# SSD intra-chunk decay and gating path: causal masking, exponent and elementwise work moved between engines, with regrouped generator steps

A Trainium2 kernel in Tile, reviewed for correctness before it was run.

## The reference

~~~python
import jax, jax.numpy as jnp
from jax import lax
import numpy as np
D_MODEL = 2048
BATCH = 1
SEQ = 256
DEPTH = 1
CHUNK = 64
SB_HEADS = 16
SB_HEAD_DIM = 128
SB_WIDTH = SB_HEADS * SB_HEAD_DIM
SB_BLOCK = 128
SSD_EXPAND = 2
SSD_INNER = SSD_EXPAND * D_MODEL
SSD_HEAD_DIM = 64
SSD_HEADS = SSD_INNER // SSD_HEAD_DIM
SSD_GROUPS = 8
SSD_STATE = 128
SSD_CONV = 4
SSD_XBC = SSD_INNER + 2 * SSD_GROUPS * SSD_STATE
SSD_CHUNK = CHUNK
D_FF = 5632
FFN_CONV = 3
N_GATES = 2
SPLITS = (SB_WIDTH, SB_WIDTH, SB_WIDTH, SSD_INNER, SSD_XBC, SSD_HEADS, D_MODEL, D_MODEL)
N_IN = sum(SPLITS)
EPS = 1e-6
kernel_name = "hybrid_sb_ssd_convffn_block"
def rms_norm(x, g):
    xf = x.astype(jnp.float32)
    y = xf * lax.rsqrt(jnp.mean(xf * xf, axis=-1, keepdims=True) + EPS)
    return (y * g.astype(jnp.float32)).astype(x.dtype)
def causal_dwconv(x, w, b):
    k_len = w.shape[0]
    s = x.shape[1]
    xp = jnp.pad(x, ((0, 0), (k_len - 1, 0), (0, 0)))
    y = b
    for k in range(k_len):
        y = y + xp[:, k:k + s] * w[k]
    return y
def stick_breaking_attention(q, k, v):
    b, h, s, dh = q.shape
    nb = s // SB_BLOCK
    scale = dh ** -0.5
    q_blocks = q.reshape(b, h, nb, SB_BLOCK, dh).transpose(2, 0, 1, 3, 4)
    k_pos = jnp.arange(s)
    def block(args):
        q_blk, i = args
        z = jnp.einsum('bhqd,bhkd->bhqk', q_blk, k).astype(jnp.float32) * scale
        q_pos = i * SB_BLOCK + jnp.arange(SB_BLOCK)
        mask = k_pos[None, :] < q_pos[:, None]
        log_keep = jnp.where(mask, jax.nn.log_sigmoid(-z), 0.0)
        after = lax.cumsum(log_keep, axis=3, reverse=True) - log_keep
        w = jnp.where(mask, jnp.exp(jax.nn.log_sigmoid(z) + after), 0.0)
        return jnp.einsum('bhqk,bhkd->bhqd', w.astype(v.dtype), v)
    out = lax.map(block, (q_blocks, jnp.arange(nb)))
    return out.transpose(1, 2, 0, 3, 4).reshape(b, h, s, dh)
def ssd_scan(xh, dt, a, bm, cm):
    b, s, h, p = xh.shape
    g, n = bm.shape[-2:]
    hg = h // g
    nc, l = s // SSD_CHUNK, SSD_CHUNK
    x = (xh * dt[..., None]).reshape(b, nc, l, g, hg, p)
    la = (dt * a).astype(jnp.float32).reshape(b, nc, l, g, hg).transpose(0, 3, 4, 1, 2)
    cs = jnp.cumsum(la, axis=-1)
    bm = bm.reshape(b, nc, l, g, n)
    cm = cm.reshape(b, nc, l, g, n)
    causal = jnp.tril(jnp.ones((l, l), dtype=bool))
    seg = cs[..., :, None] - cs[..., None, :]
    decay = jnp.exp(jnp.where(causal, seg, -jnp.inf))
    cb = jnp.einsum('bclgn,bcsgn->bcgls', cm, bm)
    y_diag = jnp.einsum('bcgls,bghcls,bcsghp->bclghp', cb, decay, x)
    decay_to_end = jnp.exp(cs[..., -1:] - cs)
    states = jnp.einsum('bclgn,bghcl,bclghp->bcghpn', bm, decay_to_end, x)
    chunk_decay = jnp.exp(cs[..., -1])
    def step(carry, inp):
        st, dec = inp
        return carry * dec[..., None, None] + st, carry
    init = jnp.zeros((b, g, hg, p, n), dtype=states.dtype)
    _, prev = lax.scan(step, init, (states.transpose(1, 0, 2, 3, 4, 5), chunk_decay.transpose(3, 0, 1, 2)))
    prev = prev.transpose(1, 0, 2, 3, 4, 5)
    y_off = jnp.einsum('bclgn,bcghpn,bghcl->bclghp', cm, prev, jnp.exp(cs))
    return (y_diag + y_off).reshape(b, s, h, p).astype(xh.dtype)
def setup_inputs(seed: int = 0) -> dict:
    key = jax.random.key(seed)
    ks = jax.random.split(key, 24)
    nrm = lambda k, shape, scale: jax.random.normal(k, shape, jnp.float32) * scale
    gain = lambda k, dim: 1.0 + 0.05 * jax.random.normal(k, (DEPTH, dim), jnp.float32)
    dt0 = jnp.exp(jax.random.uniform(ks[5], (DEPTH, SSD_HEADS), jnp.float32, np.log(1e-3), np.log(1e-1)))
    return {
        "x": nrm(ks[0], (BATCH, SEQ, D_MODEL), 1.0),
        "norm_mix_pre": gain(ks[1], D_MODEL),
        "w_in": nrm(ks[2], (DEPTH, D_MODEL, N_IN), D_MODEL ** -0.5),
        "ssd_conv_w": nrm(ks[3], (DEPTH, SSD_CONV, SSD_XBC), SSD_CONV ** -0.5),
        "ssd_conv_b": nrm(ks[4], (DEPTH, SSD_XBC), 0.01),
        "dt_bias": dt0 + jnp.log(-jnp.expm1(-dt0)),
        "a_log": jnp.log(jax.random.uniform(ks[6], (DEPTH, SSD_HEADS), jnp.float32, 1.0, 16.0)),
        "d_skip": gain(ks[7], SSD_HEADS),
        "ssd_norm": gain(ks[8], SSD_INNER),
        "w_sb_proj": nrm(ks[9], (DEPTH, SB_WIDTH, D_MODEL), SB_WIDTH ** -0.5),
        "w_ssd_proj": nrm(ks[10], (DEPTH, SSD_INNER, D_MODEL), SSD_INNER ** -0.5),
        "w_out": nrm(ks[11], (DEPTH, D_MODEL, D_MODEL), D_MODEL ** -0.5),
        "norm_mix_post": gain(ks[12], D_MODEL),
        "norm_ffn_pre": gain(ks[13], D_MODEL),
        "w_up": nrm(ks[14], (DEPTH, D_MODEL, 2 * D_FF), D_MODEL ** -0.5),
        "ffn_conv_w": nrm(ks[15], (DEPTH, FFN_CONV, 2 * D_FF), FFN_CONV ** -0.5),
        "ffn_conv_b": nrm(ks[16], (DEPTH, 2 * D_FF), 0.01),
        "w_down": nrm(ks[17], (DEPTH, D_FF, D_MODEL), D_FF ** -0.5),
        "norm_ffn_post": gain(ks[18], D_MODEL),
    }
def reference(x, norm_mix_pre, w_in, ssd_conv_w, ssd_conv_b, dt_bias, a_log, d_skip, ssd_norm,
              w_sb_proj, w_ssd_proj, w_out, norm_mix_post, norm_ffn_pre, w_up, ffn_conv_w,
              ffn_conv_b, w_down, norm_ffn_post):
    b, s, _ = x.shape
    cuts = list(np.cumsum(SPLITS)[:-1])
    for i in range(DEPTH):
        h = rms_norm(x, norm_mix_pre[i])
        proj = h @ w_in[i]
        q, k, v, z, xbc, dt, g_sb, g_ssd = jnp.split(proj, cuts, axis=-1)
        to_heads = lambda t: t.reshape(b, s, SB_HEADS, SB_HEAD_DIM).transpose(0, 2, 1, 3)
        o_sb = stick_breaking_attention(to_heads(q), to_heads(k), to_heads(v))
        o_sb = o_sb.transpose(0, 2, 1, 3).reshape(b, s, SB_WIDTH)
        xbc = jax.nn.silu(causal_dwconv(xbc, ssd_conv_w[i], ssd_conv_b[i]))
        xs, bm, cm = jnp.split(xbc, [SSD_INNER, SSD_INNER + SSD_GROUPS * SSD_STATE], axis=-1)
        dt = jax.nn.softplus(dt + dt_bias[i])
        a = -jnp.exp(a_log[i])
        xh = xs.reshape(b, s, SSD_HEADS, SSD_HEAD_DIM)
        y = ssd_scan(xh, dt, a,
                     bm.reshape(b, s, SSD_GROUPS, SSD_STATE),
                     cm.reshape(b, s, SSD_GROUPS, SSD_STATE))
        y = (y + xh * d_skip[i][:, None]).reshape(b, s, SSD_INNER) * jax.nn.silu(z)
        y = rms_norm(y.reshape(b, s, SSD_GROUPS, SSD_INNER // SSD_GROUPS),
                     ssd_norm[i].reshape(SSD_GROUPS, SSD_INNER // SSD_GROUPS)).reshape(b, s, SSD_INNER)
        merged = (jax.nn.sigmoid(g_sb) * (o_sb @ w_sb_proj[i])
                  + jax.nn.sigmoid(g_ssd) * (y @ w_ssd_proj[i]))
        x = x + rms_norm(merged @ w_out[i], norm_mix_post[i])
        h = rms_norm(x, norm_ffn_pre[i])
        u = causal_dwconv(h @ w_up[i], ffn_conv_w[i], ffn_conv_b[i])
        gate, val = jnp.split(u, [D_FF], axis=-1)
        f = (jax.nn.gelu(gate, approximate=True) * val) @ w_down[i]
        x = x + rms_norm(f, norm_ffn_post[i])
    return x
_drawn_inputs = setup_inputs
def setup_inputs(seed=0):
    import zlib
    import numpy as np
    out = dict(_drawn_inputs(seed))
    spreads = {}
    factors = {'ssd_conv_b': 5.898, 'ffn_conv_b': 6.889}
    for name, (base, spread) in spreads.items():
        noise = np.random.default_rng([zlib.crc32(name.encode()), seed]).standard_normal(out[name].shape)
        drawn = base * np.exp(spread * noise) if base else spread * noise
        out[name] = __import__('jax').numpy.asarray(drawn.astype(out[name].dtype))
    for name, factor in factors.items():
        out[name] = (out[name] * factor).astype(out[name].dtype)
    return out
~~~

## The kernel before

This version passed the check below.

~~~python
from contextlib import ExitStack
import numpy as np
import concourse.bass as bass
import concourse.tile as tile
from concourse import mybir
from concourse.masks import make_identity
from concourse._compat import with_exitstack
F32 = mybir.dt.float32
F32R = mybir.dt.float32r
AF = mybir.ActivationFunctionType
ALU = mybir.AluOpType
AX = mybir.AxisListType
PSUM = bass.MemoryType.PSUM
P = 128
T = 256
KT = 16
GROUPS = 8
FF_T = 44
EPS = 1e-6
SCALE = 128 ** -0.5
C_CW = 0
C_CB = C_CW + 48 * 4
C_FW = C_CB + 48
C_FB = C_FW + 88 * 3
C_N = KT + C_FB + 88
LNEXP = "natural_log_exp_and_others"
ACT_DVE = {mybir.EngineType.Activation, mybir.EngineType.DVE}
WBUFS = 5
RBUFS = 5
@with_exitstack
def block_kernel(ctx, tc, xT, xN, wts, vecs, rows, hvec, dskip, gain, out):
    nc = tc.nc
    n_units = wts.shape[0]
    const = ctx.enter_context(tc.tile_pool(name="const", bufs=1))
    wraw = ctx.enter_context(tc.tile_pool(name="wraw", bufs=RBUFS))
    wspl = ctx.enter_context(tc.tile_pool(name="wspl", bufs=WBUFS))
    slots = ctx.enter_context(tc.tile_pool(name="slots", bufs=15))
    dram = ctx.enter_context(tc.tile_pool(name="dram", bufs=1, space=bass.MemoryType.DRAM))
    pmm = ctx.enter_context(tc.tile_pool(name="pmm", bufs=4, space=PSUM))
    work = ctx.enter_context(ExitStack())
    tmp = work.enter_context(tc.tile_pool(name="tmp_a", bufs=2))
    paux = work.enter_context(tc.tile_pool(name="paux_a", bufs=4, space=PSUM))
    def slot(dtype, shape, name):
        return slots.tile([P] + shape, dtype, tag="slot", name=name)
    def act_chunk(name):
        return slot(F32R, [4, 2, T], name)
    def split(hi, lo, src):
        nc.scalar.copy(hi, src)
        nc.vector.tensor_tensor(lo, src, hi.bitcast(F32), op=ALU.subtract)
    def lnexp():
        tc.keep_in_program_order(nc.scalar.preload_act_table_set(LNEXP))
    raw_t, spl_t = {}, {}
    state = {"u": 0, "at": 0}
    def load(u, parts=1):
        raw = wraw.tile([P, 1024], F32, tag="raw", name=f"raw{u}")
        n = 1024 // parts
        for i in range(parts):
            nc.sync.dma_start(raw[:, i * n:(i + 1) * n], wts[u][:, i * n:(i + 1) * n])
        raw_t[u] = raw
    def prep(parts=1):
        v = state["u"]
        state["u"] += 1
        if v not in raw_t:
            load(v)
        raw = raw_t.pop(v)
        hi = wspl.tile([P, 1024], F32R, tag="whi", name=f"whi{v}")
        lo = wspl.tile([P, 1024], F32R, tag="wlo", name=f"wlo{v}")
        spl_t[v] = (hi, lo)
        n = 1024 // parts
        for i in range(parts):
            w = slice(i * n, (i + 1) * n)
            split(hi[:, w], lo[:, w], raw[:, w])
            yield
    def unit(ahead=WBUFS - 2):
        u = state["at"]
        state["at"] += 1
        while state["u"] <= min(u + ahead, n_units - 1):
            for _ in prep():
                pass
        return spl_t.pop(u)
    def mm_bank(name):
        return pmm.tile([P, 512], F32, tag="mm", name=name)
    def feat_tile(ps, hi, lo, c, act, k, last):
        w = slice(c * P, (c + 1) * P)
        nc.tensor.matmul(ps, hi[:, w], act[:, k % 4, :, :].rearrange("p s t -> p (s t)"), start=(k == 0), stop=last)
        nc.tensor.matmul(ps[:, :T], lo[:, w], act[:, k % 4, 0, :], start=False, stop=last, skip_group_check=True)
    def feat_mm(acts, name):
        ps = mm_bank(name)
        for k in range(KT):
            if k % 8 == 0:
                hi, lo = unit()
            feat_tile(ps, hi, lo, k % 8, acts[k // 4], k, k == KT - 1)
        return ps
    def feat_mms(acts, pss):
        for kc in range(4):
            for i, ps in enumerate(pss):
                if i % 2 == 0:
                    hi, lo = unit()
                for k in range(4):
                    feat_tile(ps, hi, lo, 4 * (i % 2) + k, acts[kc], 4 * kc + k, 4 * kc + k == KT - 1)
    def feat_sum(ps, dst):
        nc.scalar.copy(dst, ps[:, T:])
        nc.vector.tensor_tensor(dst, dst, ps[:, :T], op=ALU.add)
    def tok_mm(acts, nk, name):
        pss = [mm_bank(f"{name}_{t}") for t in range(2)]
        for k in range(nk):
            if k % 2 == 0:
                hi, lo = unit()
            w = slice(k % 2 * 512, k % 2 * 512 + 512)
            for t in range(2):
                ah, al = (acts[k // 4][:, k % 4, s, t * P:(t + 1) * P] for s in range(2))
                nc.tensor.matmul(pss[t], ah, hi[:, w], start=(k == 0), stop=False)
                nc.tensor.matmul(pss[t], ah, lo[:, w], start=False, stop=False)
                nc.tensor.matmul(pss[t], al, hi[:, w], start=False, stop=(k == nk - 1))
            if k % 4 == 3:
                pump()
        return pss
    bg = []
    def pump():
        if bg:
            try:
                next(bg[0])
            except StopIteration:
                bg.pop(0)
    def drain():
        while bg:
            pump()
    gpre = const.tile([P, KT], F32, name="gpre")
    nc.scalar.dma_start(gpre, vecs[:, 0:KT])
    vec = const.tile([P, C_N - KT], F32, name="vec")
    a_ch, x_raw = [], []
    for c in range(4):
        xr = slot(F32, [4, T], f"x{c}")
        nc.sync.dma_start(xr, xT[:, 4 * c:4 * c + 4, :])
        for u in range(2 * c, min(2 * c + 2, RBUFS)):
            load(u, 2 if u == 0 else 1)
        x_raw.append(xr)
    nc.sync.dma_start(vec, vecs[:, KT:])
    hv = const.tile([64, 2], F32, name="hv")
    nc.sync.dma_start(hv, hvec)
    with tc.manual_schedule(engines=ACT_DVE):
        lnexp()
        for c in range(4):
            ac = act_chunk(f"a{c}")
            steps = prep(2 if c == 0 else 1)
            for j in range(4):
                g = gpre[:, 4 * c + j:4 * c + j + 1]
                nc.scalar.activation(ac[:, j, 0, :], x_raw[c][:, j, :], AF.Copy, scale=g)
                nc.vector.scalar_tensor_tensor(ac[:, j, 1, :], x_raw[c][:, j, :], g, ac[:, j, 0, :].bitcast(F32), op0=ALU.mult, op1=ALU.subtract)
                if j == 3 or c == 0 and j == 1:
                    next(steps)
            for _ in prep():
                pass
            a_ch.append(ac)
            sqc = slot(F32, [4 * T], f"xsq{c}")
            xf_c = x_raw[c].rearrange("p k t -> p (k t)")
            nc.gpsimd.tensor_tensor(sqc, xf_c, xf_c, op=ALU.mult)
            if c == 0:
                xsq = sqc
            else:
                nc.gpsimd.tensor_tensor(xsq, xsq, sqc, op=ALU.add)
    for n in (512, 256):
        nc.gpsimd.tensor_tensor(xsq[:, :n], xsq[:, :n], xsq[:, n:2 * n], op=ALU.add)
    dsk = const.tile([P, 64], F32, name="dsk")
    nc.gpsimd.dma_start(dsk, dskip.partition_broadcast(P))
    ident = const.tile([P, P], F32, name="ident")
    make_identity(nc, ident)
    ones = const.tile([P, P], F32, name="ones")
    nc.gpsimd.memset(ones, 1.0)
    def tri(name, src, base, cm, step, pool=const):
        t = pool.tile([P, P], F32, name=name, bufs=1)
        nc.gpsimd.affine_select(out=t, in_=src, pattern=[[step, P]], compare_op=ALU.is_ge, fill=0.0, base=base, channel_multiplier=cm)
        return t
    m_le = tri("m_le", ones, 0, -1, 1)
    m_gt = tri("m_gt", ones, -1, 1, -1)
    w_a = tri("w_a", m_le, -64, 1, 0, tmp)
    w_b = tri("w_b", m_gt, 63, -1, 0, tmp)
    m_cen = const.tile([P, P], F32, name="m_cen")
    nc.gpsimd.tensor_tensor(m_cen, w_a, w_b, op=ALU.subtract)
    rstd_bc = const.tile([P, T], F32, name="rstd_bc")
    rstd_tok = const.tile([P, 2], F32, name="rstd_tok")
    dt_tok = const.tile([P, 2, 64], F32, name="dt_tok")
    la_tok = const.tile([P, 2, 64], F32, name="la_tok")
    cs_tok = const.tile([P, 2, 64], F32, name="cs_tok")
    dec0 = const.tile([P, 64], F32, name="dec0")
    ecs1 = const.tile([P, 64], F32, name="ecs1")
    def rsqrt_mean(dst, src, n, name):
        v = tmp.tile([P, 2], F32, tag="rs_v", name=f"{name}_v")
        q = tmp.tile([P, 2], F32, tag="rs_q", name=f"{name}_q")
        nc.vector.tensor_scalar(v, src, 1.0 / n, EPS, op0=ALU.mult, op1=ALU.add)
        nc.scalar.activation(q, v, AF.Ln)
        nc.scalar.activation(dst, q, AF.Exp, scale=-0.5)
        nc.vector.tensor_tensor(q, dst, dst, op=ALU.mult)
        nc.vector.scalar_tensor_tensor(q, q, -0.5, v, op0=ALU.mult, op1=ALU.mult)
        nc.vector.scalar_tensor_tensor(dst, q, 1.5, dst, op0=ALU.add, op1=ALU.mult)
    def tok_to_bc(dst, src, pool, tag, name):
        dg = tmp.tile([P, T], F32, tag="diag", name=f"{name}_dg", bufs=1)
        ps = pool.tile([P, 512], F32, tag=tag, name=f"{name}_ps")
        for t in range(2):
            nc.vector.tensor_scalar(dg[:, t * P:(t + 1) * P], ident, src[:, t:t + 1], None, op0=ALU.mult)
        nc.tensor.matmul(ps[:, :T], ones, dg, start=True, stop=True)
        nc.vector.tensor_copy(dst, ps[:, :T])
    cs_dram = dram.tile([64, T], F32, name="cs_dram")
    dts = slot(F32, [8, T], "dts")
    def dt_work():
        z, az, e, s, s2, p, csT = (dts[:64, n, :] for n in range(7))
        nc.vector.tensor_tensor(z, z, rstd_bc[:64, :], op=ALU.mult)
        nc.vector.tensor_scalar(z, z, hv[:, 0:1], None, op0=ALU.add)
        nc.scalar.activation(az, z, AF.Abs)
        nc.scalar.activation(e, az, AF.Exp, scale=-1.0)
        na = tmp.tile([64, 1], F32, tag="dt_na", name="dt_na", bufs=1)
        tc.keep_in_program_order(nc.scalar.activation(na, hv[:, 1:2], AF.Exp))
        nc.vector.tensor_scalar(az, e, 2.0, None, op0=ALU.add)
        nc.vector.reciprocal(az, az)
        nc.vector.tensor_tensor(s, e, az, op=ALU.mult)
        nc.vector.tensor_tensor(s2, s, s, op=ALU.mult)
        nc.vector.tensor_scalar(p, s2, 1.0 / 17, None, op0=ALU.mult)
        for j in range(7, 0, -1):
            nc.vector.scalar_tensor_tensor(p, p, 1.0 / (2 * j + 1), s2, op0=ALU.add, op1=ALU.mult)
        nc.vector.scalar_tensor_tensor(p, p, 1.0, s, op0=ALU.add, op1=ALU.mult)
        nc.vector.tensor_scalar(z, z, 0.0, None, op0=ALU.max)
        nc.vector.scalar_tensor_tensor(z, p, 2.0, z, op0=ALU.mult, op1=ALU.add)
        nc.vector.tensor_scalar(e, z, na, -1.0, op0=ALU.mult, op1=ALU.mult)
        yield
        yield
        pt = paux.tile([P, 512], F32, tag="aux", name="dt_pt")
        for t in range(2):
            nc.tensor.transpose(pt[:, t * 64:t * 64 + 64], z[:, t * P:(t + 1) * P], ident[:64, :64])
            nc.tensor.transpose(pt[:, 128 + t * 64:192 + t * 64], e[:, t * P:(t + 1) * P], ident[:64, :64])
        nc.vector.tensor_copy(dt_tok, pt[:, 0:128].rearrange("p (t h) -> p t h", t=2))
        nc.vector.tensor_copy(la_tok, pt[:, 128:256].rearrange("p (t h) -> p t h", t=2))
        yield
        pc = paux.tile([P, 512], F32, tag="aux", name="dt_pc")
        for t in range(2):
            nc.tensor.matmul(pc[:64, t * P:(t + 1) * P], la_tok[:, t, :], m_cen, start=True, stop=True)
        nc.vector.tensor_copy(csT, pc[:64, :T])
        nc.gpsimd.dma_start(cs_dram, csT)
        pd = paux.tile([P, 512], F32, tag="aux", name="dt_pd")
        for t in range(2):
            nc.tensor.matmul(pd[:, t * 64:t * 64 + 64], m_cen, la_tok[:, t, :], start=True, stop=True)
        nc.tensor.matmul(pd[:, 128:192], m_gt, la_tok[:, 0, :], start=True, stop=True)
        nc.tensor.matmul(pd[:, 192:256], m_le, la_tok[:, 1, :], start=True, stop=True)
        nc.vector.tensor_copy(cs_tok, pd[:, 0:128].rearrange("p (t h) -> p t h", t=2))
        nc.scalar.activation(dec0, pd[:, 128:192], AF.Exp)
        nc.scalar.activation(ecs1, pd[:, 192:256], AF.Exp)
    y_ch = []
    def conv_in(ps, ti):
        raw = tmp.tile([P, T], F32, tag="cv_raw", name=f"cvr{ti}", bufs=3)
        feat_sum(ps, raw)
        return raw
    def conv_silu(raw, ti, dst):
        acc = tmp.tile([P, T], F32, tag="cv_acc", name=f"cva{ti}")
        w = lambda k: vec[:, C_CW + 4 * ti + k:C_CW + 4 * ti + k + 1]
        nc.vector.tensor_tensor(raw, raw, rstd_bc, op=ALU.mult)
        nc.scalar.activation(acc, raw, AF.Identity, scale=w(3), bias=vec[:, C_CB + ti:C_CB + ti + 1])
        for j in range(1, 4):
            nc.vector.scalar_tensor_tensor(acc[:, j:], raw[:, :T - j], w(3 - j), acc[:, j:], op0=ALU.mult, op1=ALU.add)
        nc.scalar.activation(dst, acc, AF.Silu)
    def bc_in(ap, n):
        return ap.unsqueeze(2).broadcast_to([P, ap.shape[1], n])
    def ssd_work(g, xf, bf, cf, xs, csb):
        h8 = slice(8 * g, 8 * g + 8)
        sz, xd = xs[:, 0], xs[:, 1]
        xw = slot(F32, [4, 512], f"xw{g}")
        mm = slot(F32, [2, 8, P], f"mm{g}")
        v3 = lambda ap: ap.rearrange("p (h d) -> p h d", h=8)
        for t in range(2):
            px = paux.tile([P, 512], F32, tag="aux", name=f"px{g}_{t}")
            for j in range(4):
                nc.tensor.transpose(px[:, j * P:(j + 1) * P], xf[j][:, t * P:(t + 1) * P], ident)
            nc.vector.tensor_tensor(v3(xw[:, t, :]), v3(px), bc_in(dt_tok[:, t, h8], 64), op=ALU.mult)
            nc.scalar.copy(xd[:, t, :], px)
            nc.gpsimd.tensor_tensor(v3(xd[:, t, :]), v3(xd[:, t, :]), bc_in(dsk[:, h8], 64), op=ALU.mult)
        nc.gpsimd.tensor_tensor(v3(xw[:, 2, :]), v3(xw[:, 0, :]), bc_in(dec0[:, h8], 64), op=ALU.mult)
        for t in range(2):
            nc.vector.tensor_tensor(mm[:, t, :, :], csb[:, :, t * P:(t + 1) * P], bc_in(cs_tok[:, t, h8], P), op=ALU.subtract)
            nc.gpsimd.affine_select(out=mm[:, t, :, :], in_=mm[:, t, :, :], pattern=[[0, 8], [1, P]], compare_op=ALU.is_ge,
                                    fill=-30000.0, base=0, channel_multiplier=-1)
        yield
        pcb = paux.tile([P, 512], F32, tag="aux", name=f"pcb{g}")
        nc.tensor.matmul(pcb[:, 0:256], bf[:, 0:P], cf, start=True, stop=True)
        nc.tensor.matmul(pcb[:, 256:384], bf[:, P:T], cf[:, P:T], start=True, stop=True)
        nc.scalar.copy(xw[:, 3, 0:P], pcb[:, P:T])
        lnexp()
        nc.scalar.activation(mm, mm, AF.Exp)
        for t in range(2):
            cb = pcb[:, 256 * t:256 * t + P].unsqueeze(1).broadcast_to([P, 8, P])
            nc.vector.tensor_tensor(mm[:, t, :, :], mm[:, t, :, :], cb, op=ALU.mult)
        yield
        po = paux.tile([P, 512], F32, tag="aux", name=f"po{g}")
        nc.tensor.matmul(po, xw[:, 3, 0:P], xw[:, 2, :], start=True, stop=True)
        cflat = csb.rearrange("p h l -> p (h l)")
        off, gn = cflat[:, 0:512], cflat[:, 512:1024]
        nc.gpsimd.dma_start(gn, gain[g].partition_broadcast(P))
        nc.vector.tensor_tensor(v3(off), v3(po), bc_in(ecs1[:, h8], 64), op=ALU.mult)
        nc.gpsimd.tensor_tensor(xd[:, 1, :], xd[:, 1, :], off, op=ALU.add)
        yield
        for t in range(2):
            pd = paux.tile([P, 512], F32, tag="aux", name=f"pd{g}_{t}")
            for h in range(8):
                nc.tensor.matmul(pd[:, h * 64:h * 64 + 64], mm[:, t, h, :], xw[:, t, h * 64:h * 64 + 64], start=True, stop=True)
            nc.vector.tensor_tensor(xd[:, t, :], xd[:, t, :], pd, op=ALU.add)
            yield
        ss = tmp.tile([P, 2], F32, tag="ss", name=f"ss{g}")
        for t in range(2):
            nc.vector.tensor_tensor(xd[:, t, :], xd[:, t, :], sz[:, t, :], op=ALU.mult)
            nc.scalar.activation(sz[:, t, :], xd[:, t, :], AF.Square, accum_out=ss[:, t:t + 1])
        rs = tmp.tile([P, 2], F32, tag="rs", name=f"rs{g}")
        lnexp()
        rsqrt_mean(rs, ss, 512, f"rg{g}")
        for t in range(2):
            nc.vector.scalar_tensor_tensor(xd[:, t, :], xd[:, t, :], rs[:, t:t + 1], gn, op0=ALU.mult, op1=ALU.mult)
        yield
        yield
        yc = act_chunk(f"y{g}")
        for t in range(2):
            to_feat(yc, t, xd[:, t, :], paux, "aux", f"pt{g}")
        y_ch.append(yc)
    def transposed(src, pool, tag, name):
        pt = pool.tile([P, 512], F32, tag=tag, name=name)
        for j in range(4):
            nc.tensor.transpose(pt[:, j * P:(j + 1) * P], src[:, j * P:(j + 1) * P], ident)
        return pt
    def split_chunk(ch, t, pt):
        split(ch[:, :, 0, t * P:(t + 1) * P], ch[:, :, 1, t * P:(t + 1) * P], pt.rearrange("p (j l) -> p j l", j=4))
    def to_feat(ch, t, src, pool, tag, name):
        split_chunk(ch, t, transposed(src, pool, tag, f"{name}_{t}"))
    def stats_x():
        ps = paux.tile([P, 512], F32, tag="aux", name="ss_x")
        for t in range(2):
            nc.tensor.matmul(ps[:, t:t + 1], xsq[:, t * P:(t + 1) * P], ones[:, 0:1], start=True, stop=True)
        rsqrt_mean(rstd_tok, ps[:, 0:2], 2048, "rx")
    first = [mm_bank(f"ps_first{i}") for i in range(3)]
    first.append(paux.tile([P, 512], F32, tag="aux", name="ps_first3"))
    feat_mms(a_ch, first)
    feat_sum(first[0][:64, :], dts[:64, 0, :])
    first = [None] + [conv_in(first[i], i - 1) for i in range(1, 4)]
    stats_x()
    for g in range(GROUPS):
        xf = []
        for j in range(4):
            xf.append(tmp.tile([P, T], F32, tag=f"xf{j}", name=f"xf{g}_{j}", bufs=1))
            if g == 0 and j < 3:
                continue
            ps = feat_mm(a_ch, f"ps_xs{g}_{j}")
            if g == 0:
                tok_to_bc(rstd_bc, rstd_tok, paux, "aux", "rx")
                bg.append(dt_work())
                for i in range(3):
                    conv_silu(first[i + 1], i, xf[i])
            conv_silu(conv_in(ps, 4 * g + j), 4 * g + j, xf[j])
            pump()
        bcs = []
        for j in range(2):
            ps = feat_mm(a_ch, f"ps_bc{g}_{j}")
            bcs.append(tmp.tile([P, T], F32, tag=f"bc{j}", name=f"bc{g}_{j}", bufs=1))
            conv_silu(conv_in(ps, 32 + 8 * j + g), 32 + 8 * j + g, bcs[j])
            pump()
        drain()
        csb = slot(F32, [8, T], f"csb{g}")
        nc.gpsimd.dma_start(csb, cs_dram[8 * g:8 * g + 8, :].partition_broadcast(P))
        xs = slot(F32, [2, 2, 512], f"xs{g}")
        bg.append(ssd_work(g, xf, bcs[0], bcs[1], xs, csb))
        pz = tok_mm(a_ch, KT, f"ps_z{g}")
        for t in range(2):
            nc.scalar.activation(xs[:, 0, t, :], pz[t], AF.Silu, scale=rstd_tok[:, t:t + 1])
    def gate(dst, name):
        for n in range(4):
            ps = tok_mm(a_ch, KT, f"{name}{n}")
            for t in range(2):
                nc.scalar.activation(dst[t][:, n * 512:(n + 1) * 512], ps[t], AF.Sigmoid, scale=rstd_tok[:, t:t + 1])
    mrg = [slot(F32, [2048], f"mrg{t}") for t in range(2)]
    gate(mrg, "ps_gssd")
    drain()
    work.close()
    for n in range(4):
        ps = tok_mm(y_ch, 32, f"ps_ssd{n}")
        for t in range(2):
            d = mrg[t][:, n * 512:(n + 1) * 512]
            nc.vector.tensor_tensor(d, d, ps[t], op=ALU.mult)
    tmp = work.enter_context(tc.tile_pool(name="tmp_d", bufs=2))
    paux = work.enter_context(tc.tile_pool(name="paux_d", bufs=1, space=PSUM))
    nones = tmp.tile([P, P], F32, name="nones", bufs=1)
    nc.gpsimd.memset(nones, -1.0)
    ntri = tri("ntri", nones, 0, 1, -1, tmp)
    ntri_r = tmp.tile([P, P], F32R, name="ntri_r", bufs=1)
    nones_r = tmp.tile([P, P], F32R, name="nones_r", bufs=1)
    nc.vector.tensor_copy(ntri_r, ntri)
    nc.vector.tensor_copy(nones_r, nones)
    o_ch = []
    def attn_work(hg, qk, vt):
        oc = act_chunk(f"o{hg}")
        o_ch.append(oc)
        for hp in range(2):
            nm = f"{hg}_{hp}"
            za = paux.tile([P, 2, T], F32, tag="za", name=f"za{nm}")
            zb = paux.tile([P, 2, P], F32, tag="zb", name=f"zb{nm}")
            for i in range(2):
                q, k = qk[:, 0, 2 * hp + i, :], qk[:, 1, 2 * hp + i, :]
                nc.tensor.matmul(za[:, i, :], k[:, 0:P], q, start=(i == 0), stop=True, skip_group_check=True)
                nc.tensor.matmul(zb[:, i, :], k[:, P:T], q[:, P:T], start=(i == 0), stop=True, skip_group_check=True)
            flat = lambda ap: ap.rearrange("p i c -> p (i c)")
            za_f, zb_f = flat(za), flat(zb)
            lt = tmp.tile([P, 768], F32, tag="lt", name=f"lt{nm}")
            lnexp()
            nc.scalar.activation(lt[:, 0:512], za_f, AF.Abs)
            nc.scalar.activation(lt[:, 512:768], zb_f, AF.Abs)
            nc.scalar.activation(lt, lt, AF.Exp, scale=-1.0)
            nc.scalar.activation(lt, lt, AF.Ln, bias=1.0)
            sp = tmp.tile([P, 768], F32, tag="sp", name=f"sp{nm}", bufs=1)
            nc.vector.scalar_tensor_tensor(sp[:, 0:512], za_f, 0.0, lt[:, 0:512], op0=ALU.max, op1=ALU.add)
            nc.vector.scalar_tensor_tensor(sp[:, 512:768], zb_f, 0.0, lt[:, 512:768], op0=ALU.max, op1=ALU.add)
            def causal(t):
                for v in (t[:, 0:512].rearrange("p (i c) -> p i c", i=2)[:, :, 0:P], t[:, 512:768].rearrange("p (i c) -> p i c", i=2)):
                    nc.gpsimd.affine_select(out=v, in_=v, pattern=[[0, 2], [1, P]], compare_op=ALU.is_ge, fill=0.0,
                                            base=-1, channel_multiplier=-1)
            causal(sp)
            sr = tmp.tile([P, 2, 768], F32R, tag="sr", name=f"sr{nm}", bufs=1)
            split(sr[:, 0, :], sr[:, 1, :], sp)
            yield
            yield
            for s in range(2):
                nc.tensor.matmul(za_f, ntri_r, sr[:, s, 0:512], start=False, stop=True, skip_group_check=True)
                nc.tensor.matmul(zb_f, ntri_r, sr[:, s, 512:768], start=False, stop=True, skip_group_check=True)
                nc.tensor.matmul(za[:, :, P:T], nones_r, sr[:, s, 512:768].rearrange("p (i c) -> p i c", i=2), start=False, stop=True,
                                 skip_group_check=True)
            nc.scalar.activation(lt[:, 0:512], za_f, AF.Exp)
            nc.scalar.activation(lt[:, 512:768], zb_f, AF.Exp)
            causal(lt)
            yield
            yield
            po = paux.tile([P, 2, T], F32, tag="po", name=f"po_{nm}", bufs=2)
            for i in range(2):
                hs = slice((2 * hp + i) * P, (2 * hp + i + 1) * P)
                nc.tensor.matmul(po[:, i, :], vt[:, 0, hs], lt[:, i * T:(i + 1) * T], start=True, stop=True)
                nc.tensor.matmul(po[:, i, P:T], vt[:, 1, hs], lt[:, 512 + i * P:512 + (i + 1) * P], start=False, stop=True,
                                 skip_group_check=True)
            split(oc[:, 2 * hp:2 * hp + 2, 0, :], oc[:, 2 * hp:2 * hp + 2, 1, :], po)
            yield
    for hg in range(4):
        qk = slot(F32, [2, 4, T], f"qk{hg}")
        for i in range(2):
            for h in range(4):
                ps = feat_mm(a_ch, f"ps_qk{hg}_{i}_{h}")
                d = qk[:, i, h, :]
                feat_sum(ps, d)
                nc.vector.scalar_tensor_tensor(d, d, SCALE if i == 0 else 1.0, rstd_bc, op0=ALU.mult, op1=ALU.mult)
                pump()
        vt = slot(F32, [2, 512], f"v{hg}")
        pv = tok_mm(a_ch, KT, f"ps_v{hg}")
        for t in range(2):
            nc.scalar.activation(vt[:, t, :], pv[t], AF.Copy, scale=rstd_tok[:, t:t + 1])
        bg.append(attn_work(hg, qk, vt))
    gat = [slot(F32, [2048], f"gat{t}") for t in range(2)]
    gate(gat, "ps_gsb")
    drain()
    work.close()
    tmp = work.enter_context(tc.tile_pool(name="tmp_f", bufs=2))
    paux = work.enter_context(tc.tile_pool(name="paux_f", bufs=4, space=PSUM))
    m_ch = []
    def merge_work(n, mc):
        for t in range(2):
            to_feat(mc, t, gat[t][:, n * 512:(n + 1) * 512], paux, "tp", f"ptm{n}")
            yield
    for n in range(4):
        ps = tok_mm(o_ch, KT, f"ps_sb{n}")
        for t in range(2):
            d = gat[t][:, n * 512:(n + 1) * 512]
            nc.vector.tensor_tensor(d, d, ps[t], op=ALU.mult)
            nc.vector.tensor_tensor(d, d, mrg[t][:, n * 512:(n + 1) * 512], op=ALU.add)
        drain()
        m_ch.append(act_chunk(f"m{n}"))
        bg.append(merge_work(n, m_ch[n]))
    xn = [slot(F32, [2048], f"xn{t}") for t in range(2)]
    for t in range(2):
        nc.gpsimd.dma_start(xn[t], xN[t * P:(t + 1) * P, :])
    def row_bc(i, name):
        t = slot(F32, [2048], name)
        nc.gpsimd.dma_start(t, rows[i].partition_broadcast(P))
        return t
    blk = lambda n: slice(n * 512, (n + 1) * 512)
    def sum_sq(dst, src, name):
        junk = tmp.tile([P, 512], F32, tag="junk", name=name)
        nc.scalar.activation(junk, src, AF.Square, accum_out=dst)
    class PostNorm:
        def __init__(self, name):
            self.name = name
            self.ss, self.v, self.r, self.q = (tmp.tile([P, 2] + d, F32, name=f"{name}_{x}", bufs=1)
                                               for x, d in (("ss", [4]), ("v", []), ("r", []), ("q", [])))
        def add(self, n, t, src):
            sum_sq(self.ss[:, t, n:n + 1], src, f"{self.name}_j{n}{t}")
        def three(self):
            nc.vector.tensor_reduce(self.v, self.ss[:, :, 0:3], axis=AX.X, op=ALU.add)
            nc.vector.tensor_scalar(self.v, self.v, 1.0 / 2048, EPS, op0=ALU.mult, op1=ALU.add)
        def last(self):
            nc.vector.scalar_tensor_tensor(self.v, self.ss[:, :, 3], 1.0 / 2048, self.v, op0=ALU.mult, op1=ALU.add)
            nc.scalar.activation(self.q, self.v, AF.Ln)
            nc.scalar.activation(self.r, self.q, AF.Exp, scale=-0.5)
        def newton(self):
            nc.vector.tensor_tensor(self.q, self.r, self.r, op=ALU.mult)
            nc.vector.scalar_tensor_tensor(self.q, self.q, -0.5, self.v, op0=ALU.mult, op1=ALU.mult)
            nc.vector.scalar_tensor_tensor(self.r, self.q, 1.5, self.r, op0=ALU.add, op1=ALU.mult)
    gpo, gfp = row_bc(0, "gpo"), row_bc(1, "gfp")
    xg = [slot(F32, [2048], f"xg{t}") for t in range(2)]
    for t in range(2):
        nc.gpsimd.tensor_tensor(xg[t], xn[t], gfp, op=ALU.mult)
    nc.gpsimd.tensor_tensor(gfp, gfp, gpo, op=ALU.mult)
    mo = [slot(F32, [2048], f"mo{t}") for t in range(2)]
    mog = [slot(F32, [2048], f"mog{t}") for t in range(2)]
    n1 = PostNorm("n1")
    lnexp()
    for n in range(4):
        ps = tok_mm(m_ch, KT, f"ps_mo{n}")
        if n < 3:
            for t in range(2):
                n1.add(n, t, ps[t])
                nc.vector.tensor_tensor(mog[t][:, blk(n)], ps[t], gfp[:, blk(n)], op=ALU.mult)
                nc.scalar.copy(mo[t][:, blk(n)], ps[t])
                nc.gpsimd.tensor_tensor(mo[t][:, blk(n)], mo[t][:, blk(n)], gpo[:, blk(n)], op=ALU.mult)
        if n == 2:
            n1.three()
    h_ch = [act_chunk(f"h{n}") for n in range(4)]
    with tc.manual_schedule(engines=ACT_DVE):
        n1.add(3, 0, ps[0])
        n1.add(3, 1, ps[1])
        nc.vector.tensor_tensor(mog[0][:, blk(3)], ps[0], gfp[:, blk(3)], op=ALU.mult)
        n1.last()
        nc.vector.tensor_tensor(mog[1][:, blk(3)], ps[1], gfp[:, blk(3)], op=ALU.mult)
        n1.newton()
        pts = {}
        lag = 3
        for i in range(8 + lag):
            if i < 8:
                n, t = divmod(i, 2)
                d = mog[t][:, blk(n)]
                nc.vector.scalar_tensor_tensor(d, d, n1.r[:, t:t + 1], xg[t][:, blk(n)], op0=ALU.mult, op1=ALU.add)
                pts[i] = transposed(d, paux, "tp", f"pth{n}_{t}")
            if i >= lag:
                n, t = divmod(i - lag, 2)
                split_chunk(h_ch[n], t, pts.pop(i - lag))
        for t in range(2):
            nc.scalar.copy(mo[t][:, blk(3)], ps[t])
            nc.gpsimd.tensor_tensor(mo[t][:, blk(3)], mo[t][:, blk(3)], gpo[:, blk(3)], op=ALU.mult)
        while state["u"] <= state["at"] + 4:
            for _ in prep():
                pass
        n2 = PostNorm("n2")
        for n in range(4):
            for t in range(2):
                d = xn[t][:, blk(n)]
                nc.vector.scalar_tensor_tensor(d, mo[t][:, blk(n)], n1.r[:, t:t + 1], d, op0=ALU.mult, op1=ALU.add)
                n2.add(n, t, d)
            if n == 2:
                n2.three()
        n2.last()
        n2.newton()
    r2 = const.tile([P, T], F32, name="r2")
    def conv3(ps, ti, name):
        raw = tmp.tile([P, T], F32, tag=f"f_raw{name}", name=f"fr{ti}")
        acc = tmp.tile([P, T], F32, tag=f"f_acc{name}", name=f"fa{ti}")
        w = lambda k: vec[:, C_FW + 3 * ti + k:C_FW + 3 * ti + k + 1]
        feat_sum(ps, raw)
        nc.vector.tensor_tensor(raw, raw, r2, op=ALU.mult)
        nc.scalar.activation(acc, raw, AF.Identity, scale=w(2), bias=vec[:, C_FB + ti:C_FB + ti + 1])
        for j in range(1, 3):
            nc.vector.scalar_tensor_tensor(acc[:, j:], raw[:, :T - j], w(2 - j), acc[:, j:], op0=ALU.mult, op1=ALU.add)
        return acc
    f_ch = []
    x2_dram = dram.tile([2, P, 2048], F32, name="x2_dram")
    def ffn_out(j, pg, pv):
        ga = conv3(pg, j, "g")
        nc.scalar.activation(ga, ga, AF.Gelu_apprx_tanh)
        va = conv3(pv, FF_T + j, "v")
        nc.vector.tensor_tensor(va, va, ga, op=ALU.mult)
        if j % 4 == 0:
            f_ch.append(act_chunk(f"f{j // 4}"))
        split(f_ch[-1][:, j % 4, 0, :], f_ch[-1][:, j % 4, 1, :], va)
    for j in range(FF_T):
        if j == 0:
            first = [mm_bank(f"ps_f0_{i}") for i in range(2)]
            feat_mms(h_ch, first)
            continue
        pg = feat_mm(h_ch, f"ps_fg{j}")
        pv = feat_mm(h_ch, f"ps_fv{j}")
        if j == 1:
            for t in range(2):
                nc.gpsimd.dma_start(x2_dram[t], xn[t])
            tok_to_bc(r2, n2.r, paux, "tp", "r2")
            ffn_out(0, *first)
        ffn_out(j, pg, pv)
    x2 = [slot(F32, [2048], f"xe{t}") for t in range(2)]
    for t in range(2):
        nc.gpsimd.dma_start(x2[t], x2_dram[t])
    fo = [slot(F32, [2048], f"fo{t}") for t in range(2)]
    n3 = PostNorm("n3")
    lnexp()
    def gained(n, t, gfo):
        nc.vector.tensor_tensor(fo[t][:, blk(n)], ps[t], gfo, op=ALU.mult)
    for n in range(4):
        gfo = tmp.tile([P, 512], F32, tag="gfo", name=f"gfo{n}")
        nc.gpsimd.dma_start(gfo, rows[2, blk(n)].partition_broadcast(P))
        ps = tok_mm(f_ch, FF_T, f"ps_fo{n}")
        if n < 3:
            for t in range(2):
                n3.add(n, t, ps[t])
                gained(n, t, gfo)
        if n == 2:
            n3.three()
    with tc.manual_schedule(engines=ACT_DVE):
        n3.add(3, 0, ps[0])
        n3.add(3, 1, ps[1])
        gained(3, 0, gfo)
        n3.last()
        gained(3, 1, gfo)
        n3.newton()
        for n in range(4):
            for t in range(2):
                parts = 2 if n == 3 and t == 1 else 1
                for i in range(parts):
                    w = slice(n * 512 + i * 256, (n + 1) * 512 - (parts - 1 - i) * 256)
                    d = fo[t][:, w]
                    nc.vector.scalar_tensor_tensor(d, d, n3.r[:, t:t + 1], x2[t][:, w], op0=ALU.mult, op1=ALU.add)
                    (nc.sync if (n + t + i) % 2 else nc.scalar).dma_start(out[t * P:(t + 1) * P, w], d)
def _m_tiles(w):
    k, n = w.shape
    return w.reshape(k // P, P, n // P, P).transpose(2, 1, 0, 3)
def _m_units(w):
    m = _m_tiles(w)
    n, _, k, _ = m.shape
    return m.reshape(n, P, k // 8, 1024).transpose(0, 2, 1, 3)
def _joint_units(w):
    m = _m_tiles(w)
    n = m.shape[0]
    return m.reshape(n // 2, 2, P, 4, 4, P).transpose(3, 0, 2, 1, 4, 5).reshape(4, n // 2, P, 1024)
def _n_units(w):
    k, n = w.shape
    return w.reshape(k // 256, 2, P, n // 512, 512).transpose(3, 0, 2, 1, 4).reshape(n // 512, k // 256, P, 1024)
def _cols(v):
    v = v.reshape(-1, v.shape[-1])
    r, n = v.shape
    return v.reshape(r, n // P, P).transpose(2, 1, 0).reshape(P, n // P * r)
def kernel(x, norm_mix_pre, w_in, ssd_conv_w, ssd_conv_b, dt_bias, a_log, d_skip, ssd_norm,
           w_sb_proj, w_ssd_proj, w_out, norm_mix_post, norm_ffn_pre, w_up, ffn_conv_w,
           ffn_conv_b, w_down, norm_ffn_post):
    import concourse.bacc as bacc
    from concourse.bass_utils import run_bass_kernel_spmd
    arr = lambda t: np.asarray(t)[0]
    x = arr(x)
    q, k, v, z, xs, b, c, dt, g_sb, g_ssd = np.split(
        arr(w_in), [2048, 4096, 6144, 10240, 14336, 15360, 16384, 16448, 18496], axis=1)
    dt = np.concatenate([dt, np.zeros((2048, 64), dt.dtype)], axis=1)
    up = arr(w_up)
    ups = _m_units(up)
    parts = [_joint_units(np.concatenate([dt, xs[:, :3 * P]], axis=1))]
    xs, q, k, b, c = (_m_units(t) for t in (xs, q, k, b, c))
    v, z = _n_units(v), _n_units(z)
    for g in range(GROUPS):
        parts += [xs[4 * g + 3 * (g == 0):4 * g + 4], b[g], c[g], z[g]]
    parts += [_n_units(g_ssd), _n_units(arr(w_ssd_proj))]
    for h in range(4):
        parts += [q[4 * h:4 * h + 4], k[4 * h:4 * h + 4], v[h]]
    parts += [_n_units(g_sb), _n_units(arr(w_sb_proj)), _n_units(arr(w_out))]
    parts.append(_joint_units(np.concatenate([up[:, :P], up[:, FF_T * P:FF_T * P + P]], axis=1)))
    parts.append(ups.reshape(2, FF_T, 2, P, 1024)[:, 1:].transpose(1, 0, 2, 3, 4))
    parts.append(_n_units(arr(w_down)))
    wts = np.concatenate([t.reshape(-1, P, 1024) for t in parts], axis=0)
    vecs = np.concatenate([_cols(arr(t)) for t in (norm_mix_pre, ssd_conv_w, ssd_conv_b, ffn_conv_w, ffn_conv_b)], axis=1)
    arrays = {
        "xT": x.T.reshape(KT, P, T).transpose(1, 0, 2),
        "xN": x,
        "wts": wts,
        "vecs": vecs,
        "rows": np.stack([arr(norm_mix_post), arr(norm_ffn_pre), arr(norm_ffn_post)]),
        "hvec": np.stack([arr(dt_bias), arr(a_log)], axis=1),
        "dskip": arr(d_skip),
        "gain": arr(ssd_norm).reshape(GROUPS, 512),
    }
    arrays = {n: np.ascontiguousarray(a) for n, a in arrays.items()}
    nc = bacc.Bacc("TRN2", target_bir_lowering=False, num_devices=1)
    args = [nc.dram_tensor(n, a.shape, mybir.dt.from_np(a.dtype), kind="ExternalInput").ap() for n, a in arrays.items()]
    args.append(nc.dram_tensor("out_dram", (T, 2048), F32, kind="ExternalOutput").ap())
    with tile.TileContext(nc) as tc:
        block_kernel(tc, *args)
    r = run_bass_kernel_spmd(nc, [arrays], core_ids=[0])
    return r.results[0]["out_dram"].reshape(1, T, 2048)
~~~

## The change

The change takes the elementwise SSD work off GpSimd. It drops the explicit decay-difference pass: ScalarE forms `exp(cs[l] - cs[s])` directly, with the negated cumulative sum as a per-partition bias. Causality moves to the small C·B matrix, which is multiplied once by `m_le`. One fused VectorE instruction then caps the decay at 1 and multiplies it by the masked matrix. The skip term, the inter-chunk weighting and the off-diagonal add also move to VectorE, and the steps are respaced so that PE does not wait for them.

~~~diff
--- before.py
+++ after.py
@@ -180,9 +180,9 @@
     rstd_bc = const.tile([P, T], F32, name="rstd_bc")
     rstd_tok = const.tile([P, 2], F32, name="rstd_tok")
     dt_tok = const.tile([P, 2, 64], F32, name="dt_tok")
     la_tok = const.tile([P, 2, 64], F32, name="la_tok")
-    cs_tok = const.tile([P, 2, 64], F32, name="cs_tok")
+    ncs_tok = const.tile([P, 2, 64], F32, name="ncs_tok")
     dec0 = const.tile([P, 64], F32, name="dec0")
     ecs1 = const.tile([P, 64], F32, name="ecs1")
     def rsqrt_mean(dst, src, n, name):
         v = tmp.tile([P, 2], F32, tag="rs_v", name=f"{name}_v")
@@ -239,9 +239,9 @@
         for t in range(2):
             nc.tensor.matmul(pd[:, t * 64:t * 64 + 64], m_cen, la_tok[:, t, :], start=True, stop=True)
         nc.tensor.matmul(pd[:, 128:192], m_gt, la_tok[:, 0, :], start=True, stop=True)
         nc.tensor.matmul(pd[:, 192:256], m_le, la_tok[:, 1, :], start=True, stop=True)
-        nc.vector.tensor_copy(cs_tok, pd[:, 0:128].rearrange("p (t h) -> p t h", t=2))
+        nc.vector.tensor_scalar(ncs_tok, pd[:, 0:128].rearrange("p (t h) -> p t h", t=2), -1.0, None, op0=ALU.mult)
         nc.scalar.activation(dec0, pd[:, 128:192], AF.Exp)
         nc.scalar.activation(ecs1, pd[:, 192:256], AF.Exp)
     y_ch = []
     def conv_in(ps, ti):
@@ -268,33 +268,34 @@
             px = paux.tile([P, 512], F32, tag="aux", name=f"px{g}_{t}")
             for j in range(4):
                 nc.tensor.transpose(px[:, j * P:(j + 1) * P], xf[j][:, t * P:(t + 1) * P], ident)
             nc.vector.tensor_tensor(v3(xw[:, t, :]), v3(px), bc_in(dt_tok[:, t, h8], 64), op=ALU.mult)
-            nc.scalar.copy(xd[:, t, :], px)
-            nc.gpsimd.tensor_tensor(v3(xd[:, t, :]), v3(xd[:, t, :]), bc_in(dsk[:, h8], 64), op=ALU.mult)
-        nc.gpsimd.tensor_tensor(v3(xw[:, 2, :]), v3(xw[:, 0, :]), bc_in(dec0[:, h8], 64), op=ALU.mult)
-        for t in range(2):
-            nc.vector.tensor_tensor(mm[:, t, :, :], csb[:, :, t * P:(t + 1) * P], bc_in(cs_tok[:, t, h8], P), op=ALU.subtract)
-            nc.gpsimd.affine_select(out=mm[:, t, :, :], in_=mm[:, t, :, :], pattern=[[0, 8], [1, P]], compare_op=ALU.is_ge,
-                                    fill=-30000.0, base=0, channel_multiplier=-1)
-        yield
+            nc.vector.tensor_tensor(v3(xd[:, t, :]), v3(px), bc_in(dsk[:, h8], 64), op=ALU.mult)
         pcb = paux.tile([P, 512], F32, tag="aux", name=f"pcb{g}")
         nc.tensor.matmul(pcb[:, 0:256], bf[:, 0:P], cf, start=True, stop=True)
         nc.tensor.matmul(pcb[:, 256:384], bf[:, P:T], cf[:, P:T], start=True, stop=True)
+        cbm = xw[:, 3, P:3 * P]
         nc.scalar.copy(xw[:, 3, 0:P], pcb[:, P:T])
+        for t in range(2):
+            nc.vector.tensor_tensor(cbm[:, t * P:(t + 1) * P], pcb[:, 256 * t:256 * t + P], m_le, op=ALU.mult)
         lnexp()
-        nc.scalar.activation(mm, mm, AF.Exp)
-        for t in range(2):
-            cb = pcb[:, 256 * t:256 * t + P].unsqueeze(1).broadcast_to([P, 8, P])
-            nc.vector.tensor_tensor(mm[:, t, :, :], mm[:, t, :, :], cb, op=ALU.mult)
+        for t in range(2):
+            for h in range(8):
+                nc.scalar.activation(mm[:, t, h, :], csb[:, h, t * P:(t + 1) * P], AF.Exp, bias=ncs_tok[:, t, 8 * g + h:8 * g + h + 1])
+        nc.vector.tensor_tensor(v3(xw[:, 2, :]), v3(xw[:, 0, :]), bc_in(dec0[:, h8], 64), op=ALU.mult)
+        yield
+        for t in range(2):
+            cb = cbm[:, t * P:(t + 1) * P].unsqueeze(1).broadcast_to([P, 8, P])
+            nc.vector.scalar_tensor_tensor(mm[:, t, :, :], mm[:, t, :, :], 1.0, cb, op0=ALU.min, op1=ALU.mult)
         yield
         po = paux.tile([P, 512], F32, tag="aux", name=f"po{g}")
         nc.tensor.matmul(po, xw[:, 3, 0:P], xw[:, 2, :], start=True, stop=True)
         cflat = csb.rearrange("p h l -> p (h l)")
         off, gn = cflat[:, 0:512], cflat[:, 512:1024]
         nc.gpsimd.dma_start(gn, gain[g].partition_broadcast(P))
         nc.vector.tensor_tensor(v3(off), v3(po), bc_in(ecs1[:, h8], 64), op=ALU.mult)
-        nc.gpsimd.tensor_tensor(xd[:, 1, :], xd[:, 1, :], off, op=ALU.add)
+        nc.vector.tensor_tensor(xd[:, 1, :], xd[:, 1, :], off, op=ALU.add)
+        yield
         yield
         for t in range(2):
             pd = paux.tile([P, 512], F32, tag="aux", name=f"pd{g}_{t}")
             for h in range(8):
~~~

## The check

The check is the build for the chip, then a run in the instruction-level simulator with its race detector on. The run must end, and the outputs must be finite and agree with the reference within bounds. The ways it can end:

A. it passes
B. a data race: two accesses to the same memory (SBUF, PSUM or DRAM) that nothing orders, a PSUM bank conflict among them
C. a semaphore race: a wait that different increments can meet, or an increment or clear that is not ordered with a wait and can change what the wait sees
D. deadlock or hang: instructions wait on each other for ever, whether the build finds the cycle, the simulator stops, or the run times out
E. NaN or inf turns up in an output or on the way
F. wrong values: finite, but they differ from the reference by more than the check allows
G. a read of memory that was never written or still holds another tile's data, or an access out of bounds
H. the build refuses the kernel: no space, an operand or instruction that the hardware rules do not allow, or a check of the builder such as low-precision accumulation
I. the chip stops the program with an error

## The review, before the run

**Layout and mask.** `m_le` is 1 where free index ≥ partition, the same condition as the removed `affine_select`. `cbm` takes `pcb[:, 0:128]` and `pcb[:, 256:384]`, the two diagonal blocks, and `xw[:, 3, 0:P]` keeps the off-diagonal one. `cbm = xw[:, 3, P:3 * P]` does not overlap it and is fully written before it is read. The sign is right: `ncs_tok` is `-cs`, and the bias adds it to `csb`.

**Operands.** Each new VectorE instruction has at most one PSUM tensor input. The bias slice is `[P, 1]`. `scalar_tensor_tensor` runs in place over identical addresses with a stride-0 second input. No GpSimd instruction touches PSUM.

**Ordering.** Tile tracks every access. The 16 exponentials read `csb` before the `gn` DMA and the `off` write reuse its bytes. `xs[:, 0]` is read in step 7. Only four pumps run during `pz`, so the Silu writes are traced first. `ncs_tok` is complete because `drain()` precedes the `csb` load.

**PSUM.** Step 1 holds px0, px1 and pcb, three of the four `aux` buffers. All three have their last reader in that step.

**Slots (15).** The extra `yield` makes `y7` step 9, while only eight pumps precede the first write of `mrg`.
- At that point there are a×4, y0–y6 (7), csb7 and xs7, which is 13. xw7 and mm7 end at step 6, so mrg0 and mrg1 take their slots.
- `y7` then needs one more. csb7 ends with the `gn` read in step 7, so the total is 4+8+1+2 = 15. It is tight but free of a cycle.
- In the group loop the peak is 4+7+4 = 15, as before.

**Numerics on the causal side.** The exponent there is ≤ 0 apart from rounding, so `min` with 1.0 changes nothing of substance.

**Least trusted place:** `nc.scalar.activation(mm[:, t, h, :], csb[:, h, t * P:(t + 1) * P], AF.Exp, bias=ncs_tok[...])`. The old code put -30000 in the non-causal entries before the exponential. The new code exponentiates the whole 128×128 block.

For l < s the argument is `cs[l] - cs[s]`, the sum of `dt·exp(a_log)` over the positions between them, which is positive. Centring through `m_cen` cancels in the difference and does not limit it. The largest entry, l=0 and s=127, sums 127 positions.

- `exp(a_log)` is uniform on 1–16, and `dt0` is log-uniform on 0.001–0.1.
- The dt projection adds noise of about unit variance before softplus, which raises the mean dt to roughly 1.5·`dt0`.
- A head with rate 12 and `dt0` 0.08 reaches about 127·12·0.12 ≈ 183.
- fp32 exp overflows above 88.7, which needs rate·`dt0` above about 0.45. Integrating over the draws gives about 13% of heads, near eight of 64. The chance that no head overflows is negligible.

So `mm` receives +inf in the upper corner. The arithmetic recovers afterwards: `op0=ALU.min` gives 1.0, `cbm` is exactly 0 there, and the product is 0. No `inf * 0` is formed, so the final output should be finite and correct.

The inf is nevertheless written to SBUF by the ACTIVATE and read by the next instruction. A simulator that demands finite results from each instruction stops at the first such head; one that inspects only outputs lets it through. The clamp comes one instruction too late to prevent the write. Masking or clamping the exponent before `AF.Exp` would close this.

Chances: A 0.34, B 0.01, C 0.01, D 0.03, E 0.55, F 0.02, G 0.01, H 0.02, I 0.01.

Forecast: E

## The result

The version produced NaN or inf.

~~~text
NonfiniteError: dt.float32@csb0_636_set+512:[[2048, 128], [1, 128]]_acted has 211 nonfinite elements, 1.287841796875%
~~~

## The repair

A later version passed the same check. Against the failing version:

~~~diff
--- before.py
+++ after.py
@@ -181,7 +181,7 @@
     rstd_tok = const.tile([P, 2], F32, name="rstd_tok")
     dt_tok = const.tile([P, 2, 64], F32, name="dt_tok")
     la_tok = const.tile([P, 2, 64], F32, name="la_tok")
-    ncs_tok = const.tile([P, 2, 64], F32, name="ncs_tok")
+    cs_tok = const.tile([P, 2, 64], F32, name="cs_tok")
     dec0 = const.tile([P, 64], F32, name="dec0")
     ecs1 = const.tile([P, 64], F32, name="ecs1")
     def rsqrt_mean(dst, src, n, name):
@@ -240,7 +240,7 @@
             nc.tensor.matmul(pd[:, t * 64:t * 64 + 64], m_cen, la_tok[:, t, :], start=True, stop=True)
         nc.tensor.matmul(pd[:, 128:192], m_gt, la_tok[:, 0, :], start=True, stop=True)
         nc.tensor.matmul(pd[:, 192:256], m_le, la_tok[:, 1, :], start=True, stop=True)
-        nc.vector.tensor_scalar(ncs_tok, pd[:, 0:128].rearrange("p (t h) -> p t h", t=2), -1.0, None, op0=ALU.mult)
+        nc.vector.tensor_copy(cs_tok, pd[:, 0:128].rearrange("p (t h) -> p t h", t=2))
         nc.scalar.activation(dec0, pd[:, 128:192], AF.Exp)
         nc.scalar.activation(ecs1, pd[:, 192:256], AF.Exp)
     y_ch = []
@@ -279,13 +279,15 @@
             nc.vector.tensor_tensor(cbm[:, t * P:(t + 1) * P], pcb[:, 256 * t:256 * t + P], m_le, op=ALU.mult)
         lnexp()
         for t in range(2):
-            for h in range(8):
-                nc.scalar.activation(mm[:, t, h, :], csb[:, h, t * P:(t + 1) * P], AF.Exp, bias=ncs_tok[:, t, 8 * g + h:8 * g + h + 1])
+            m = mm[:, t, :, :]
+            nc.vector.tensor_tensor(m, csb[:, :, t * P:(t + 1) * P], bc_in(cs_tok[:, t, h8], P), op=ALU.subtract)
+            nc.scalar.activation(m, m, AF.Relu, scale=-1.0)
+            nc.scalar.activation(m, m, AF.Exp, scale=-1.0)
         nc.vector.tensor_tensor(v3(xw[:, 2, :]), v3(xw[:, 0, :]), bc_in(dec0[:, h8], 64), op=ALU.mult)
         yield
         for t in range(2):
             cb = cbm[:, t * P:(t + 1) * P].unsqueeze(1).broadcast_to([P, 8, P])
-            nc.vector.scalar_tensor_tensor(mm[:, t, :, :], mm[:, t, :, :], 1.0, cb, op0=ALU.min, op1=ALU.mult)
+            nc.vector.tensor_tensor(mm[:, t, :, :], mm[:, t, :, :], cb, op=ALU.mult)
         yield
         po = paux.tile([P, 512], F32, tag="aux", name=f"po{g}")
         nc.tensor.matmul(po, xw[:, 3, 0:P], xw[:, 2, :], start=True, stop=True)
~~~

## Which parts matter

Each of these was run through the same check:

- only the part of the repair at lines 288 to 288 (from `nc.vector.scalar_tensor_tensor(mm[:, t, :, :], mm[:, t, :, :], 1.0, cb`) of the failing version: produced NaN or inf, as before
- the repair without its part at lines 288 to 288 (from `nc.vector.scalar_tensor_tensor(mm[:, t, :, :], mm[:, t, :, :], 1.0, cb`) of the failing version: passed the check

## Why

**The fault.** The failing line is `nc.scalar.activation(mm[:, t, h, :], csb[:, h, t * P:(t + 1) * P], AF.Exp, bias=ncs_tok[:, t, 8 * g + h:8 * g + h + 1])`. Partition s holds the bias `-cs[s]`, and free index l holds `cs[l]`, so each element is exp(cs[l] - cs[s]) over the whole 128×128 block.

For l ≥ s the exponent is a sum of negative steps and is harmless. For l < s it is positive and grows with s - l. The old code overwrote those entries with `fill=-30000.0` before the exponential. The change moved the causal mask to `cbm` and the bound to `op0=ALU.min`, and both reach the decay only after the exponential. An fp32 exponential overflows above about 88.7.

**The message.** The region `[[2048, 128], [1, 128]]` is 128 partitions by 128 columns. The partition step 2048 equals 8 × 256, the fp32 elements in a row of `csb`. Read in the same unit, the offset 512 is 2 × 256, which is h = 2 and t = 0 of group 0. The suffix `_acted` suggests that the tool tested the function's result, not its input.

The count fits the far corner of the non-causal side. In that block, (128-k)(129-k)/2 entries have s - l ≥ k. At k = 108 this is 210, beside the reported 211 of 16384. That means a decay of about 88.7 / 108 ≈ 0.82 per position. The inputs allow it: `exp(a_log)` goes up to 16, and the bias alone sets dt up to 0.1 before projection noise. Real steps vary with position, so this is a match of size, not a proof of each element.

**The repair.** It computes cs[l] - cs[s] on VectorE and then applies two ScalarE instructions, `AF.Relu, scale=-1.0` and `AF.Exp, scale=-1.0`. The first gives max(cs[s] - cs[l], 0), and the second gives exp(min(cs[l] - cs[s], 0)). No exponent is positive, so every value is at most 1, apart from the error of the exponential, and no inf is formed. The mask in `cbm` then zeroes the non-causal entries, which hold exp(0) apart from rounding. This removes the overflow itself and does not merely hide it from the check.

The return from `ncs_tok` to `cs_tok` belongs to the same step, because the subtraction needs the positive sum. By the code it cures nothing alone (not run). Keeping `ncs_tok` and adding it before the clamp should serve as well (not run).

The change at line 288, from `scalar_tensor_tensor` with `ALU.min` to a plain multiply, has no part in the cure. Alone it produced NaN or inf as before, and the repair without it passed. After the clamp the `min` is redundant.

**Not settled.** No run shows whether the failing version would have given right outputs with the finiteness check off. By the code it should: min(inf, 1.0) is 1.0, and the masked factor is 0. The runs also do not show how many other heads overflow, since the tool reports only the one it stopped at.

## On a chip

Probably only the checker objects: whatever large value or inf `AF.Exp` returns, `op0=ALU.min` should cap it at 1.0 and the zero in `cbm` should remove it. This rests on the code and was not run on a chip; the Trainium skill's page "ScalarE: Activation LUTs" gives exp of +Inf as +Inf but not the result for a large finite input, and nothing shown states how VectorE's `min` treats inf.

## The review in hindsight

The review forecast E, and the run confirmed it at the line it trusted least. The deciding step was "The new code exponentiates the whole 128×128 block", followed by an estimate of the exponent from the input draws and a comparison with 88.7. It also checked that centring by `m_cen` cancels in the difference, which closes the tempting argument that centring keeps the sums small.

Its suggested remedy, "Masking or clamping the exponent before `AF.Exp`", is what the later version does. Its remark that the clamp "comes one instruction too late" agrees with the part runs, where line 288 made no difference.

The hesitation that left 0.34 on a pass was whether the check looks only at outputs. The kernel's code could not settle that, though the check's ending E, "NaN or inf turns up in an output or on the way", already spoke for intermediate values. The message, with `_acted` in the name, points to a test at the activation itself.

## What to carry to other kernels

When a mask or a clamp is moved from before an exponential to after it, bound the exponent over the whole tile, the discarded entries included, with the real ranges of the inputs. A later `min` and a zero factor together may repair the result (a zero factor alone would make NaN of an inf), but they do not stop the exponential from producing inf, and this check stopped at that value. Clamping the exponent first, as exp(-relu(-d)) does, kept the late mask and passed; it leaves the kept entries unchanged here because their exponents are at most 0 apart from rounding.
